# A change to a kernel

A Trainium2 kernel in Tile. Each change is traced through the code before it is run; then its result is given, and at the end why.

## The inputs

From the reference program:

~~~python
D_MODEL = 1024
BATCH = 1
SEQ = 256
DEPTH = 1
CHUNK = 64
Q_BLOCK = 128
MEM_LEN = 256
MEM_HEADS = 4
MEM_DIM = D_MODEL // MEM_HEADS
FOX_DIM = 64
FOX_W = D_MODEL // 4
FOX_HEADS = FOX_W // FOX_DIM
DIFF_QK_DIM = 32
DIFF_V_DIM = 2 * DIFF_QK_DIM
DIFF_W = D_MODEL // 4
DIFF_HEADS = DIFF_W // DIFF_V_DIM
HGRN_DIM = 128
HGRN_W = D_MODEL - FOX_W - DIFF_W
HGRN_HEADS = HGRN_W // HGRN_DIM
MIX_W = FOX_W + DIFF_W + HGRN_W
IN_SIZES = (FOX_W, FOX_W, FOX_W, FOX_HEADS, DIFF_W, DIFF_W, DIFF_W, HGRN_W, HGRN_W, HGRN_W, HGRN_W)
IN_W = sum(IN_SIZES)
N_EXPERTS = 16
N_GROUPS = 4
EXPERTS_PER_GROUP = N_EXPERTS // N_GROUPS
TOP_K = 2
EXPERT_FF = D_MODEL // 2
ALPHA = (2 * DEPTH) ** 0.25
BETA = (8 * DEPTH) ** -0.25
LN_EPS = 1e-5
kernel_name = 'hybrid_fox_diff_hgrn2_moe_encoder'
_drawn_inputs = setup_inputs
def setup_inputs(seed: int = 0) -> dict:
    key = jax.random.key(seed)
    ks = jax.random.split(key, 26)
    f32 = jnp.float32
    def nrm(k, shape, scale):
        return jax.random.normal(k, shape, f32) * scale
    d = D_MODEL
    return {
        'x': nrm(ks[0], (BATCH, SEQ, d), 1.0),
        'mem': nrm(ks[1], (BATCH, MEM_LEN, d), 1.0),
        'ln_in_g': 1.0 + nrm(ks[2], (d,), 0.02),
        'ln_in_b': nrm(ks[3], (d,), 0.02),
        'w_in': nrm(ks[4], (DEPTH, d, IN_W), d ** -0.5),
        'fox_fb': jax.random.uniform(ks[5], (DEPTH, FOX_HEADS), f32, 1.0, 3.0),
        'lam_q1': nrm(ks[6], (DEPTH, DIFF_QK_DIM), 0.1),
        'lam_k1': nrm(ks[7], (DEPTH, DIFF_QK_DIM), 0.1),
        'lam_q2': nrm(ks[8], (DEPTH, DIFF_QK_DIM), 0.1),
        'lam_k2': nrm(ks[9], (DEPTH, DIFF_QK_DIM), 0.1),
        'diff_norm_g': 1.0 + nrm(ks[10], (DEPTH, DIFF_V_DIM), 0.02),
        'hgrn_lb': nrm(ks[11], (DEPTH, HGRN_W), 0.1),
        'hgrn_norm_g': 1.0 + nrm(ks[12], (DEPTH, HGRN_DIM), 0.02),
        'w_out': nrm(ks[13], (DEPTH, MIX_W, d), BETA * MIX_W ** -0.5),
        'mem_wq': nrm(ks[14], (DEPTH, d, d), d ** -0.5),
        'mem_wk': nrm(ks[15], (DEPTH, d, d), d ** -0.5),
        'mem_wv': nrm(ks[16], (DEPTH, d, d), d ** -0.5),
        'mem_wo': nrm(ks[17], (DEPTH, d, d), BETA * d ** -0.5),
        'router_w': nrm(ks[18], (d, N_EXPERTS), d ** -0.5),
        'router_b': nrm(ks[19], (N_EXPERTS,), 0.01),
        'w1': nrm(ks[20], (DEPTH, N_EXPERTS, d, EXPERT_FF), d ** -0.5),
        'w3': nrm(ks[21], (DEPTH, N_EXPERTS, d, EXPERT_FF), d ** -0.5),
        'w2': nrm(ks[22], (DEPTH, N_EXPERTS, EXPERT_FF, d), BETA * EXPERT_FF ** -0.5),
        'ln_g': 1.0 + nrm(ks[23], (DEPTH, 3, d), 0.02),
        'ln_b': nrm(ks[24], (DEPTH, 3, d), 0.02),
    }
def setup_inputs(seed=0):
    import zlib
    import numpy as np
    out = dict(_drawn_inputs(seed))
    spreads = {}
    factors = {'lam_q1': 2.692,
     'lam_k1': 2.687,
     'lam_k2': 8.0,
     'diff_norm_g': 3.487,
     'hgrn_norm_g': 3.507}
    for name, (base, spread) in spreads.items():
        noise = np.random.default_rng([zlib.crc32(name.encode()), seed]).standard_normal(out[name].shape)
        drawn = base * np.exp(spread * noise) if base else spread * noise
        out[name] = jnp.asarray(drawn.astype(out[name].dtype))
    for name, factor in factors.items():
        out[name] = (out[name] * factor).astype(out[name].dtype)
    return out
~~~

## The kernel

This version passes the check below. Parts that the changes do not touch are left out, as marked.

~~~python
import math
from contextlib import ExitStack
import concourse.bass as bass
import concourse.tile as tile
from concourse import mybir
from concourse.masks import make_identity
from concourse._compat import with_exitstack
F32 = mybir.dt.float32
F32R = mybir.dt.float32r
BF = mybir.dt.bfloat16
I32 = mybir.dt.int32
AF = mybir.ActivationFunctionType
OP = mybir.AluOpType
AX = mybir.AxisListType
PSUM = bass.MemoryType.PSUM
P = 128
T = 256
D = 1024
KT = 8
# ... lines 20 to 22 left out
ALPHA = 2.0 ** 0.25
IALPHA = 1.0 / ALPHA
EPS = 1e-5
LAM_INIT = 0.2
NEG = -1e30
SLOT = 8 * 260
# ... lines 29 to 37 left out
):
    nc = tc.nc
    V, S, G, TE = nc.vector, nc.scalar, nc.gpsimd, nc.tensor
    def tap(name, ap):
        if dbg is not None and name in dbg:
            nc.sync.dma_start(dbg[name], ap)
    x, mem, w_in, w_out = x[0], mem[0], w_in[0], w_out[0]
    mem_wq, mem_wk, mem_wv, mem_wo = mem_wq[0], mem_wk[0], mem_wv[0], mem_wo[0]
    w1, w3, w2 = w1[0], w3[0], w2[0]
    out = out[0]
    const = ctx.enter_context(tc.tile_pool(name="const", bufs=1))
    small = ctx.enter_context(tc.tile_pool(name="small", bufs=4))
    keep = ctx.enter_context(tc.tile_pool(name="keep", bufs=1))
    ringa = ctx.enter_context(tc.tile_pool(name="ringa", bufs=1))
    p1 = ctx.enter_context(tc.tile_pool(name="p1", bufs=4, space=PSUM))
    p2 = ctx.enter_context(tc.tile_pool(name="p2", bufs=2, space=PSUM))
    xa_ctx = ExitStack()
# ... lines 55 to 61 stand in the diff
    def ring():
        pool, tag = slots[ring_pos[0] % len(slots)]
        ring_pos[0] += 1
        slot_n[0] += 1
        return pool.tile([P, SLOT], F32, tag=tag, name=f"w_{slot_n[0]}")
# ... lines 67 to 73 stand in the diff
    def ps1(name):
        cnt[0] += 1
        return p1.tile([P, 512], F32, tag="p1", name=f"{name}_{cnt[0]}")
    def ps2(name):
        cnt[0] += 1
        return p2.tile([P, 1024], F32, tag="p2", name=f"{name}_{cnt[0]}")
    xz = keep.tile([P, 2, D], F32, tag="xz", name="xz")
    for tb in range(2):
        nc.sync.dma_start(xz[:, tb, :], x[tb * P:(tb + 1) * P, :])
# ... lines 83 to 88 left out
    S.dma_start(vecs[65:66, 0:64], diff_norm_g)
    S.dma_start(vecs[65:66, 64:128], diff_norm_g)
    def load_w(src, c0, n):
        t = ring()
        nc.sync.dma_start(
            t[:, :KT * n].rearrange("p (k n) -> p k n", k=KT),
# ... lines 95 to 100 stand in the diff
    make_identity(nc, identb)
    epsc = const.tile([P, 2], F32, tag="epsc", name="epsc")
    G.memset(epsc[:, 0:1], EPS)
    G.memset(epsc[:, 1:2], EPS * IALPHA * IALPHA)
    rowU = mix.tile([P, 2, P], F32, tag="rowU", name="rowU")
    G.memset(rowU, 1.0)
    G.affine_select(out=rowU[:, 0, :], in_=rowU[:, 0, :], compare_op=OP.is_ge, fill=0.0,
                    base=0, pattern=[[1, P]], channel_multiplier=-1)
    rowG = mix.tile([P, 2, P], F32, tag="rowG", name="rowG")
    G.memset(rowG, 8.0)
    G.affine_select(out=rowG[:, 1, :], in_=rowG[:, 1, :], compare_op=OP.is_gt, fill=0.0,
# ... lines 112 to 115 left out
        G.affine_select(out=foxm[:, i, 1, :], in_=foxm[:, i, 1, :], compare_op=OP.is_ge,
                        fill=NEG, base=0, pattern=[[-1, P]], channel_multiplier=1)
    dfm = mix.tile([P, 3, P], BF, tag="dfm", name="dfm")
# ... lines 119 to 121 left out
    LEVELS = [128, 64, 32, 16, 8, 4, 2]
    lmask = {}
    for B in LEVELS:
# ... lines 125 to 128 left out
        G.affine_select(out=m, in_=m, compare_op=OP.is_ge, fill=0.0, base=0,
                        pattern=[[-B, P // B], [0, B]], channel_multiplier=1)
        G.affine_select(out=m, in_=m, compare_op=OP.is_ge, fill=0.0, base=h - 1,
                        pattern=[[B, P // B], [0, B]], channel_multiplier=-1)
        lmask[B] = m.rearrange("p a b -> p (a b)")
    ones_seg = mix.tile([P, 8, 64], BF, tag="ones_seg", name="ones_seg")
# ... lines 135 to 138 left out
    G.affine_select(out=strict[:, 0, :], in_=strict[:, 0, :], compare_op=OP.is_gt, fill=0.0,
                    base=0, pattern=[[1, P]], channel_multiplier=-1)
    iota1 = const.tile([P, CAP], F32, tag="iota1", name="iota1")
    G.iota(iota1, pattern=[[1, CAP]], base=1, channel_multiplier=0,
           allow_small_or_imprecise_dtypes=True)
    tiew = const.tile([P, 4], F32, tag="tiew", name="tiew")
    G.iota(tiew, pattern=[[-1, 4]], base=4, channel_multiplier=0,
           allow_small_or_imprecise_dtypes=True)
    iota16 = const.tile([P, NE], F32, tag="iota16", name="iota16")
    G.iota(iota16, pattern=[[1, NE]], base=0, channel_multiplier=0,
           allow_small_or_imprecise_dtypes=True)
# ... lines 150 to 154 left out
    fb = const.tile([P, 4], F32, tag="fb", name="fb")
    G.dma_start(fb, fox_fb.to_broadcast([P, 4]))
    lamv = const.tile([P, 4, 32], F32, tag="lamv", name="lamv")
# ... lines 158 to 163 left out
    dg8 = const.tile([P, 1], F32, tag="dg8", name="dg8")
# ... lines 165 to 169 left out
    def bcast_rows(ln, gb):
        for i in range(2):
            src = (ln_in_g, ln_in_b)[i].unsqueeze(0) if ln < 0 else (ln_g, ln_b)[i][0, ln:ln + 1, :]
            row = keep.tile([1, D], F32, tag="row", name=f"row{ln}_{i}")
            G.dma_start(row, src)
            G.partition_broadcast(gb[:, i, :], row)
        return gb
    def rsqrt(dst, v, eps_ap, eps, n):
        l = sm([P, n], "rs_l")
        S.activation(l, v, AF.Ln, bias=eps_ap)
        S.activation(dst, l, AF.Exp, scale=-0.5)
        a = sm([P, n], "rs_a")
        V.scalar_tensor_tensor(a, v, eps, dst, op0=OP.add, op1=OP.mult)
# ... lines 183 to 190 left out
        mv = sm([P, 2], "mv")
# ... lines 192 to 195 left out
    def do_split(full, a, k0, k1, c0, c1):
        hi, lo = a
        S.copy(hi[:, k0:k1, c0:c1], full)
        V.tensor_sub(lo[:, k0:k1, c0:c1], full, hi[:, k0:k1, c0:c1].bitcast(F32))
    def to_T(src, ln, a, tb, full=None, raw=False):
        ps = ps2("tr")
        for kt in range(KT):
            TE.transpose(ps[:, kt * P:(kt + 1) * P], src[:, kt * P:(kt + 1) * P], ident)
        c0, c1 = tb * P, (tb + 1) * P
        for half in range(2):
            k0, k1 = half * 4, half * 4 + 4
            if full is None:
                cnt[0] += 1
                f = xa.tile([P, 4, P], F32, tag="tf", name=f"tf_{cnt[0]}", bufs=2)
            else:
                f = full[:, k0:k1, c0:c1]
            if raw:
                i = ps[:, half * 512:(half + 1) * 512].rearrange("p (k t) -> p k t", k=4)
                if half == 0:
                    S.copy(f, i)
                else:
                    V.tensor_copy(f, i)
            else:
                for kt in range(k0, k1):
                    if half == 0:
                        S.activation(f[:, kt - k0, :], ps[:, kt * P:(kt + 1) * P], AF.Identity,
                                     scale=gcol(ln, kt), bias=bcol(ln, kt))
                    else:
                        V.tensor_scalar(f[:, kt - k0, :], ps[:, kt * P:(kt + 1) * P],
                                        gcol(ln, kt), bcol(ln, kt), op0=OP.mult, op1=OP.add)
            if a is not None:
                do_split(f, a, k0, k1, c0, c1)
    def split_w(wt):
        t, n = wt
        cnt[0] += 1
        wh = xa.tile([P, SLOT], F32R, tag="wh", name=f"wh_{cnt[0]}", bufs=2)
        wl = xa.tile([P, SLOT], F32R, tag="wl", name=f"wl_{cnt[0]}", bufs=2)
        for half in range(2):
            sl = slice(half * 4 * n, (half + 1) * 4 * n)
            S.copy(wh[:, sl], t[:, sl])
            V.tensor_sub(wl[:, sl], t[:, sl], wh[:, sl].bitcast(F32))
        return tuple(a[:, :KT * n].rearrange("p (k n) -> p k n", k=KT) for a in (wh, wl))
    def proj_a(o, w, cb, a):
        wh, wl = w
        ah, al = a
        c = slice(cb * P, (cb + 1) * P)
        for kt in range(KT):
            TE.matmul(o, wh[:, kt, c], ah[:, kt, :], start=(kt == 0), stop=False)
# ... lines 244 to 266 stand in the diff
        to_T(z, -1, hT, tb)
# ... lines 268 to 330 stand in the diff
    A01 = hA[:, 1024:1536].rearrange("p (n t) -> p n t", n=4)
    G.memset(hA[:, :1024], 0.0)
    def bc(ap, n):
        return ap.to_broadcast(list(ap.shape[:-1]) + [n])
    def apply_level(Sps, mask):
        V.copy_predicated(A, mask.bitcast(mybir.dt.int16).unsqueeze(1).to_broadcast([P, 8, P]),
                          Sps.rearrange("p (n t) -> p n t", n=8))
    def level_x(B):
        X = w6(f"X{B}")[:, :1024]
        cf = hc.rearrange("p a t -> p (a t)")
        hB = B // 2
        xv = X.rearrange("p (n b) -> p n b", b=B)
        cv = cf.rearrange("p (n b) -> p n b", b=B)
        kv = hk.rearrange("p a t -> p (a t)").rearrange("p (n b) -> p n b", b=B)
# ... lines 345 to 355 stand in the diff
            s01 = sm([P, 4, 1], "s01")
            V.tensor_add(s01, cv[:, :, 63:64], cv[:, :, 127:128])
            V.tensor_sub(xv[:, :, :64], bc(s01, 64), cv[:, :, :64])
            V.tensor_sub(xv[:, :, 64:128], bc(cv[:, :, 127:128], 64), cv[:, :, 64:128])
            V.tensor_copy(xv[:, :, 128:192], cv[:, :, 128:192])
            V.tensor_add(xv[:, :, 192:256], cv[:, :, 192:256], bc(cv[:, :, 191:192], 64))
            S.activation(X, X, AF.Exp)
# ... lines 363 to 388 stand in the diff
            if tb == 0:
                TE.matmul(po[:, c], A[:, 2 * n, :], hv[:, 0, c], start=True, stop=True)
            else:
                TE.matmul(po[:, c], A01[:, n, :], hv[:, 0, c], start=True, stop=False)
                TE.matmul(po[:, c], A[:, 2 * n + 1, :], hv[:, 1, c], start=False, stop=True)
        sq = w6("hsq")
        ss = sm([P, 4], "hss")
        pov = po.rearrange("p (n d) -> p n d", n=4)
        S.activation(sq[:, :512], po, AF.Square, scale=math.sqrt(1.0 / 128))
        V.reduce_sum(ss, sq[:, :512].rearrange("p (n d) -> p n d", n=4), axis=AX.X)
        rs = sm([P, 4], "hrs")
        rsqrt(rs, ss, epsc[:, 0:1], EPS, 4)
        yo = sq[:, 512:1024]
        V.tensor_mul(yo.rearrange("p (n d) -> p n d", n=4), pov, bc(rs.unsqueeze(2), P))
        V.tensor_mul(yo, yo, hgs[:, tb, :])
        pt = ps1("hyT")
        for n in range(4):
# ... lines 406 to 439 stand in the diff
        nm = sm([P, nh], name + "nm")
        V.tensor_scalar_mul(nm, mx, -scale)
        se = sm([P, nh], name + "se")
        for i in range(nh):
            S.activation(dst_view[:, i], ps_view[:, i], AF.Exp, scale=scale,
                         bias=nm[:, i:i + 1], accum_out=se[:, i:i + 1])
# ... lines 446 to 454 stand in the diff
        banks = [psl[:, par * 512:par * 512 + 2 * ns] for par in range(2)]
        for par in range(2):
            bv = banks[par]
            mrhs = foxm[:, :, 1, :] if tb == 0 else foxm.rearrange("p a b t -> p (a b t)")
            TE.matmul(bv if tb else bv.rearrange("p (a t) -> p a t", a=2), identb, mrhs,
                      start=True, stop=False)
        for pr in range(2):
            for par in range(2):
                rows = slice(64 * par, 64 * par + 64)
                TE.matmul(banks[par][:, pr * ns:(pr + 1) * ns], fq[rows, pr, tq], fk[rows, pr, :ns],
                          start=False, stop=False)
        for pr in range(2):
            for par in range(2):
                hd = 2 * pr + par
# ... lines 469 to 477 left out
        psv = psl.rearrange("p (a c) -> p a c", a=2)[:, :, :2 * ns].rearrange(
            "p a (b s) -> p a b s", b=2)
        mx = sm([P, 2, 2], "fmx")
        V.reduce_max(mx, psv, axis=AX.X)
# ... lines 482 to 485 left out
        for hh in range(4):
            S.activation(pv[:, hh, :], psv[:, hh // 2, hh % 2, :], AF.Exp, scale=0.125,
                         bias=nm[:, hh:hh + 1], accum_out=se[:, hh:hh + 1])
        r = sm([P, 4], "fr")
        V.reciprocal(r, se)
        for hh in range(4):
            V.tensor_scalar(pv[:, hh, :], pv[:, hh, :], r[:, hh:hh + 1], None, op0=OP.mult)
        for sb in range(tb + 1):
            pt = ps1("fpt")
            for hh in range(4):
                TE.transpose(pt[:, hh * P:(hh + 1) * P], pv[:, hh, sb * P:(sb + 1) * P], ident)
            ptv = pt.rearrange("p (h t) -> p h t", h=4)
            if sb == 0:
# ... lines 499 to 582 stand in the diff
        S.activation(rs, rs, AF.Exp, scale=-0.5)
        V.tensor_mul(a, ms, rs)
# ... lines 585 to 647 stand in the diff
        for hd in range(4):
            for kk in range(2):
                TE.matmul(psl[:, hd * 256:(hd + 1) * 256], qT[:, 2 * hd + kk, tq],
                          kT[:, 2 * hd + kk, :], start=(kk == 0), stop=(kk == 1))
        pv = Pm[:, 4 * tb:4 * tb + 4, :]
        r = softmax_rows(psl.rearrange("p (h s) -> p h s", h=4), pv, 4, 1.0 / 16, "m")
        for hd in range(4):
            V.tensor_scalar(pv[:, hd, :], pv[:, hd, :], r[:, hd:hd + 1], None, op0=OP.mult)
        for sb in range(2):
            pt = ps1("mpt")
            for hd in range(4):
# ... lines 659 to 663 left out
        for g in range(2):
            pa = ps1("ma")
            for dd in range(4):
                d = 4 * g + dd
                for sb in range(2):
                    TE.matmul(pa[:, dd * P:(dd + 1) * P], mv[:, sb, d * P:(d + 1) * P],
                              PmT[:, tb, sb, d // 2, :], start=(sb == 0), stop=(sb == 1))
            cnt[0] += 1
            f = xa.tile([P, 4, P], F32, tag="tf", name=f"tf_{cnt[0]}", bufs=2)
            if g == 0:
                S.copy(f, pa.rearrange("p (k t) -> p k t", k=4))
# ... lines 675 to 681 stand in the diff
    scores = sm([P, 2, NE], "scores")
    lg = ps1("lg")
    for tb in range(2):
        ln_norm(xz[:, tb, :], 1, EPSA)
        to_T(xz[:, tb, :], 1, None, tb, full=h2T)
        rp = ps1("rp")
        for g in range(4):
            for k2 in range(2):
                kt = 2 * g + k2
                TE.matmul(rp[32 * g:32 * g + 32, :P], rw[:, kt, :], h2T[:, kt, tb * P:(tb + 1) * P],
                          start=(k2 == 0), stop=(k2 == 1), tile_position=(0, 32 * g))
        rs = xa.tile([P, 4, P], F32, tag="tf", name=f"rs_{tb}", bufs=2)[:, 0, :]
# ... lines 694 to 696 left out
        V.reduce_sum(z, lg[:, tb * P:(tb + 1) * P].rearrange("p (g e) -> p e g", g=4)[:, :NE, :],
                     axis=AX.X)
        S.activation(z, z, AF.Exp, scale=-1.0)
# ... lines 700 to 717 left out
    V.tensor_tensor(t1, t1, t2, op=OP.max)
# ... lines 719 to 721 left out
    V.reduce_max(gm, gs, axis=AX.X)
    V.tensor_tensor(t1, gs, bc(gm.unsqueeze(2), 4), op=OP.is_ge)
    V.tensor_mul(t1, t1, tiew.unsqueeze(1).to_broadcast([P, 2, 4]))
    V.reduce_max(gm, t1, axis=AX.X)
    V.tensor_tensor(t2, t1, bc(gm.unsqueeze(2), 4), op=OP.is_equal)
# ... lines 727 to 730 left out
    V.tensor_tensor(mskg, bg, bc(t2.unsqueeze(3), 4), op=OP.mult)
    V.tensor_tensor(mskg, mskg, bc(ing.unsqueeze(3), 4), op=OP.add)
# ... lines 733 to 735 left out
    for tb in range(2):
# ... lines 737 to 747 left out
    V.reduce_sum(gsum, oh, axis=AX.X)
    V.reciprocal(gsum, gsum)
    V.tensor_tensor(gate, oh, bc(gsum.unsqueeze(2), NE), op=OP.mult)
# ... lines 751 to 753 left out
    pp = ps1("pos")
# ... lines 755 to 758 left out
    TE.matmul(pp[:, 2 * NE:3 * NE], strict[:, 1, :], selb[:, 1, :], start=False, stop=True)
    pos = const.tile([P, 2, NE], F32, tag="pos", name="pos")
    V.scalar_tensor_tensor(pos, pp[:, :2 * NE].rearrange("p (b e) -> p b e", b=2), 1.0, sel,
                           op0=OP.add, op1=OP.mult)
    cmax = sm([P, 1], "cmax")
# ... lines 764 to 769 stand in the diff
        ws = []
        for src in (w1, w3):
            for c in range(2):
                t = ring()
                tv = t[:, :2048].rearrange("p (k n) -> p k n", k=4)
                nc.sync.dma_start(tv, src[e, 512 * c:512 * c + 512, :].rearrange(
                    "(k p) n -> p k n", p=P))
                ws.append(tv)
# ... lines 778 to 783 left out
    def mt_tile(shape, name, bufs, dt=F32):
        cnt[0] += 1
        return moe.tile(shape, dt, tag=name, name=f"{name}_{cnt[0]}", bufs=bufs)
    for pr in range(NE // 2):
# ... lines 788 to 790 left out
        for tb in range(2):
# ... lines 792 to 797 left out
        for kt in range(KT):
# ... lines 799 to 802 left out
        for kt in range(KT):
            if kt < 4:
                S.activation(xgT[:, kt, :], xg[:, kt * P:(kt + 1) * P], AF.Identity,
                             scale=gcol(1, kt), bias=bcol(1, kt))
# ... lines 807 to 809 left out
        for ee in range(2):
# ... lines 811 to 842 left out
            for tb in range(2):
                cp = ps2("cp")
                for half in range(2):
                    rows = slice(64 * half, 64 * half + 64)
# ... lines 847 to 850 left out
    with tc.If(rv > CAP):
# ... lines 852 to 854 left out
        for tb in range(2):
# ... lines 856 to 862 left out
        V.tensor_scalar(go, pos, float(CAP), None, op0=OP.is_gt)
        V.tensor_mul(go, go, gate)
        V.tensor_scalar_mul(go, go, IALPHA)
        for e in range(NE):
            ws = load_expert(e)
            for tb in range(2):
# ... lines 869 to 878 left out
                tp = ps1("ohT")
                for c in range(4):
                    TE.transpose(tp[:, c * P:(c + 1) * P], hid[:, c * P:(c + 1) * P], ident)
                hT4 = mt_tile([P, 512], "ysb", 2)
                V.tensor_copy(hT4, tp)
                yp = ps2("oy")
                for half in range(2):
                    for kt in range(4):
                        TE.matmul(yp[:, half * 512:half * 512 + 512], hT4[:, kt * P:(kt + 1) * P],
                                  ws[4 + kt // 2][:, kt % 2, half * 512:half * 512 + 512],
# ... lines 889 to 894 stand in the diff
        ln_norm(z, 1, EPSA)
        V.tensor_mul(z, z, gb[:, 0, :])
        V.tensor_add(z, z, gb[:, 1, :])
        nc.sync.dma_start(out[tb * P:(tb + 1) * P, :], z)
_INS = ['x', 'mem', 'ln_in_g', 'ln_in_b', 'w_in', 'fox_fb', 'lam_q1', 'lam_k1', 'lam_q2', 'lam_k2',
        'diff_norm_g', 'hgrn_norm_g', 'w_out', 'mem_wq', 'mem_wk', 'mem_wv', 'mem_wo',
        'router_w', 'router_b', 'w1', 'w3', 'w2', 'ln_g', 'ln_b']
_OUTS = [((1, 256, 1024), 'float32')]
def kernel(**inputs):
# ... lines 904 to 910 left out
    for name in _INS:
        a = _np.ascontiguousarray(inputs[name])
        arrays[f"in_{name}_dram"] = a
        args.append(nc.dram_tensor(f"in_{name}_dram", a.shape, _mybir.dt.from_np(a.dtype), kind="ExternalInput").ap())
    for i, (shape, dtype) in enumerate(_OUTS):
        dt = _mybir.dt.from_np(_np.dtype(dtype))
        args.append(nc.dram_tensor(f"out_{i}_dram", shape, dt, kind="ExternalOutput").ap())
# ... lines 918 to 922 left out
~~~

## The check

Each version is built for the chip and then run in the instruction-level simulator with its race detector on. The run must end, and the outputs must be finite and agree with the reference within bounds. A version can fail by a data race, a semaphore race, a deadlock, NaN or inf, wrong values, a read of memory that it has not written, or a refusal by the build. The simulator fills memory that was never written with NaN and refuses most reads of bytes that still belong to an earlier tile. Tile gives a tile its slot at its first write; tiles of one tag take their slots in the order in which the code first writes them, while other ready work may be reordered; a deadlock over slots is found when the kernel is built. The race detector takes semaphore waits and drains, with what follows from them, as order. Queue order serves between TensorE's matmuls and transposes, except in the row-tile case below; on another engine it does not order a compute instruction's write after an earlier compute instruction's read, whatever the distance. It also counts as data races, when nothing orders them, two engines on one PSUM bank and 32-partition quadrant, reads included; two matmuls from different row tiles of one tiling mode into one bank and quadrant; and two Pool instructions in which different Q7 cores both read or both write the same 16 partitions, the cores being counted from each operand's start partition. A wait on an engine's compute instruction covers its earlier compute instructions. Most reads of SBUF or PSUM bytes last written under another tensor's name are refused, padding included.

## Change 1, to the kernel above

~~~diff
--- before.py
+++ after.py
@@ -55,7 +55,7 @@
     xa = xa_ctx.enter_context(tc.tile_pool(name="xa", bufs=1))
     mix_ctx = ExitStack()
     mix = mix_ctx.enter_context(tc.tile_pool(name="mix", bufs=1, side="right"))
-    NA = 4
+    NA = 3
     slots = [(ringa, f"wa{i}") for i in range(NA)]
     ring_pos = [0]
     slot_n = [0]
@@ -67,7 +67,7 @@
     cnt = [0]
     def t8(dt=F32):
         cnt[0] += 1
-        return xa.tile([P, KT, T], dt, tag="t8", name=f"t8_{cnt[0]}", bufs=6)
+        return xa.tile([P, KT, T], dt, tag="t8", name=f"t8_{cnt[0]}", bufs=7)
     def sm(shape, name, dt=F32):
         cnt[0] += 1
         return small.tile(shape, dt, tag=f"sm_{'_'.join(map(str, shape))}_{dt}", name=f"{name}_{cnt[0]}")
@@ -95,6 +95,7 @@
             src[:, c0:c0 + n].rearrange("(k p) n -> p k n", p=P),
         )
         return t, n
+    S.preload_act_table_set("natural_log_exp_and_others")
     ident = const.tile([P, P], F32, tag="ident", name="ident")
     make_identity(nc, ident)
     identb = const.tile([P, P], BF, tag="identb", name="identb")
@@ -244,23 +245,185 @@
             TE.matmul(o, wh[:, kt, c], al[:, kt, :], start=False, stop=False)
         for kt in range(KT):
             TE.matmul(o, wl[:, kt, c], ah[:, kt, :], start=False, stop=(kt == KT - 1))
-    def proj_b(o, w, tb, a):
+    def proj_b(o, w, tb, a, order=range(KT)):
         wh, wl = w
         ah, al = a
         c = slice(tb * P, (tb + 1) * P)
-        for kt in range(KT):
-            TE.matmul(o, ah[:, kt, c], wh[:, kt, :], start=(kt == 0), stop=False)
+        order = list(order)
+        for kt in order:
+            TE.matmul(o, ah[:, kt, c], wh[:, kt, :], start=(kt == order[0]), stop=False)
             TE.matmul(o, al[:, kt, c], wh[:, kt, :], start=False, stop=False)
-        for kt in range(KT):
-            TE.matmul(o, ah[:, kt, c], wl[:, kt, :], start=False, stop=(kt == KT - 1))
+        for kt in order:
+            TE.matmul(o, ah[:, kt, c], wl[:, kt, :], start=False, stop=(kt == order[-1]))
+    LOGEXP, SILU = "natural_log_exp_and_others", "silu_and_others"
+    def preload(name):
+        tc.keep_in_program_order(S.preload_act_table_set(name))
     def pair():
         return t8(F32R), t8(F32R)
-    W = {}
-    for name, c0 in (("hq0", 1540), ("hq1", 1796)):
-        W[name] = load_w(w_in, c0, 256)
+    jobs = []
+    n_load, n_split = [0], [0]
+    def add_job(src, c0, n, fn):
+        jobs.append([src, c0, n, fn, None])
+    def ahead(loads, splits):
+        while n_load[0] < min(loads, len(jobs)):
+            j = jobs[n_load[0]]
+            j[4] = load_w(*j[:3])
+            n_load[0] += 1
+        while n_split[0] < min(splits, len(jobs)):
+            j = jobs[n_split[0]]
+            j[4] = split_w(j[4])
+            n_split[0] += 1
+    done = [0]
+    def run(n=1):
+        for _ in range(n):
+            i = done[0]
+            ahead(i + 4, i + 2)
+            jobs[i][3](jobs[i][4])
+            done[0] += 1
+    def rows2(t):
+        return t.rearrange("p k t -> p (k t)").rearrange("p (b c) -> p b c", b=2)
+    def job_a(dst, a, evac):
+        def fn(w):
+            ps = ps1("pa")
+            for cb in range(2):
+                proj_a(ps[:, cb * T:(cb + 1) * T], w, cb, a)
+            evac(dst, ps.rearrange("p (a t) -> p a t", a=2))
+        return fn
+    def job_b(dst, a, evac):
+        def fn(w):
+            ps = ps1("pb")
+            for tb in range(2):
+                proj_b(ps[:, tb * 256:(tb + 1) * 256], w, tb, a)
+            evac(dst, ps.rearrange("p (a t) -> p a t", a=2))
+        return fn
+    def silu(dst, src):
+        S.activation(dst, src, AF.Silu)
     hT = pair()
+    memT = pair()
+    kT = t8()
+    hq = mix.tile([P, 4, T], F32, tag="hq", name="hq")
+    hk = mix.tile([P, 4, T], F32, tag="hk", name="hk")
+    hc = mix.tile([P, 4, T], F32, tag="hc", name="hc")
+    hv = mix.tile([P, 2, 512], F32, tag="hv", name="hv")
+    hgs = mix.tile([P, 2, 512], F32, tag="hgs", name="hgs")
+    fq = mix.tile([P, 2, T], F32, tag="fq", name="fq")
+    fk = mix.tile([P, 2, T], F32, tag="fk", name="fk")
+    fv = mix.tile([P, 2, 256], F32, tag="fv", name="fv")
+    dq = mix.tile([P, 2, T], F32, tag="dq", name="dq")
+    dk = mix.tile([P, 2, T], F32, tag="dk", name="dk")
+    dv = mix.tile([P, 2, 256], F32, tag="dv", name="dv")
+    lf = sm([P, 2, 4], "lf")
+    def w6(name, dt=F32):
+        cnt[0] += 1
+        return mix.tile([P, 1536], dt, tag="w6", name=f"{name}_{cnt[0]}", bufs=4)
+    def job_hf(i):
+        def fn(w):
+            ps = ps1("hf")
+            for cb in range(2):
+                proj_a(ps[:, cb * T:(cb + 1) * T], w, cb, hT)
+            if i == 0:
+                preload(LOGEXP)
+            psv = ps.rearrange("p (a t) -> p a t", a=2)
+            t = w6("hfe")
+            e = t[:, :512].rearrange("p (a t) -> p a t", a=2)
+            l = t[:, 512:1024].rearrange("p (a t) -> p a t", a=2)
+            k = hk[:, 2 * i:2 * i + 2, :]
+            S.activation(e, psv, AF.Abs)
+            S.activation(e, e, AF.Exp, scale=-1.0)
+            S.activation(e, e, AF.Ln, bias=1.0)
+            V.scalar_tensor_tensor(l, psv, 0.0, e, op0=OP.min, op1=OP.subtract)
+            V.scalar_tensor_tensor(k, psv, -1.0, l, op0=OP.mult, op1=OP.add)
+            S.activation(k, k, AF.Exp)
+            V.tensor_tensor_scan(hc[:, 2 * i:2 * i + 2, :].rearrange("p a t -> p (a t)"),
+                                 ones_seg.rearrange("p a b -> p (a b)"),
+                                 l.rearrange("p a t -> p (a t)"), 0.0, op0=OP.mult, op1=OP.add)
+        return fn
+    def job_fv(w):
+        for tb in range(2):
+            ps = ps1("fv")
+            proj_b(ps[:, :260], w, tb, hT)
+            V.tensor_copy(fv[:, tb, :], ps[:, :256])
+            V.tensor_add(lf[:, tb, :], ps[:, 256:260], fb)
+        fe = sm([P, 2, 4], "fe")
+        S.activation(fe, lf, AF.Abs)
+        S.activation(fe, fe, AF.Exp, scale=-1.0)
+        S.activation(fe, fe, AF.Ln, bias=1.0)
+        V.scalar_tensor_tensor(lf, lf, 0.0, fe, op0=OP.min, op1=OP.subtract)
+    mv_holder = []
+    def job_mv(i):
+        def fn(w):
+            if not mv_holder:
+                mv_holder.append(rows2(t8()))
+            job_b(mv_holder[0][:, :, 256 * i:256 * i + 256], memT, V.tensor_copy)(w)
+        return fn
+    def job_mk(i):
+        return job_a(kT[:, 2 * i:2 * i + 2, :], memT, S.copy)
+    for i in range(2):
+        add_job(mem_wk, 256 * i, 256, job_mk(i))
+    for i in range(2):
+        add_job(w_in, 1540 + 256 * i, 256, job_a(hq[:, 2 * i:2 * i + 2, :], hT, silu))
+    for i in range(2):
+        add_job(w_in, 3076 + 256 * i, 256, job_b(hgs[:, :, 256 * i:256 * i + 256], hT, silu))
+    for i in range(2):
+        add_job(w_in, 2052 + 256 * i, 256, job_hf(i))
+    for i in range(2):
+        add_job(w_in, 2564 + 256 * i, 256, job_b(hv[:, :, 256 * i:256 * i + 256], hT, V.tensor_copy))
+    add_job(w_in, 0, 256, job_a(fq, hT, S.copy))
+    add_job(w_in, 256, 256, job_a(fk, hT, S.copy))
+    add_job(w_in, 512, 260, job_fv)
+    add_job(w_in, 772, 256, job_a(dq, hT, S.copy))
+    add_job(w_in, 1028, 256, job_a(dk, hT, S.copy))
+    add_job(w_in, 1284, 256, job_b(dv, hT, V.tensor_copy))
+    def res_jobs(wsrc, a, order):
+        zp = []
+        def half(i, tb, w):
+            if not zp:
+                zp.extend([ps2("z0"), ps2("z1")])
+            c = slice(256 * i, 256 * i + 256)
+            proj_b(zp[tb][:, c], w, tb, a, order)
+            V.scalar_tensor_tensor(xz[:, tb, c], zp[tb][:, c], IALPHA, h[:, tb, c],
+                                   op0=OP.mult, op1=OP.add)
+        hold = []
+        def job(i):
+            def fn(w):
+                if i < 2:
+                    half(i, 0, w)
+                    half(i, 1, w)
+                elif i == 2:
+                    half(2, 0, w)
+                    hold.append(w)
+                else:
+                    half(3, 0, w)
+                    half(2, 1, hold[0])
+                    half(3, 1, w)
+            return fn
+        for i in range(4):
+            add_job(wsrc, 256 * i, 256, job(i))
+    for i in range(2, 4):
+        add_job(mem_wk, 256 * i, 256, job_mk(i))
+    yTs, h1T, at, qT = [], [], [], []
+    for i in range(3):
+        add_job(mem_wv, 256 * i, 256, job_mv(i))
+    res_jobs(w_out, yTs, (4, 5, 6, 7, 0, 1, 2, 3))
+    add_job(mem_wv, 768, 256, job_mv(3))
+    def job_mq(i):
+        def fn(w):
+            if not qT:
+                qT.append(t8())
+            job_a(qT[0][:, 2 * i:2 * i + 2, :], h1T, S.copy)(w)
+        return fn
+    for i in range(4):
+        add_job(mem_wq, 256 * i, 256, job_mq(i))
+    res_jobs(mem_wo, at, range(KT))
     h = keep.tile([P, 2, D], F32, tag="h", name="h")
-    gb = bcast_rows(-1, t8().rearrange("p k t -> p (k t)").rearrange("p (b c) -> p b c", b=2))
+    mt = rows2(t8())
+    for tb in range(2):
+        nc.sync.dma_start(mt[:, tb, :], mem[tb * P:(tb + 1) * P, :])
+    ahead(2, 0)
+    for tb in range(2):
+        to_T(mt[:, tb, :], 0, memT, tb, raw=True)
+    ahead(3, 1)
+    gb = bcast_rows(-1, rows2(t8()))
     for tb in range(2):
         z = xz[:, tb, :]
         ln_norm(z, 0, EPS)
@@ -268,63 +431,7 @@
     for tb in range(2):
         G.tensor_mul(h[:, tb, :], xz[:, tb, :], gb[:, 0, :])
         G.tensor_add(h[:, tb, :], h[:, tb, :], gb[:, 1, :])
-    tap("h0", h)
-    hq = mix.tile([P, 4, T], F32, tag="hq", name="hq")
-    hk = mix.tile([P, 4, T], F32, tag="hk", name="hk")
-    hc = mix.tile([P, 4, T], F32, tag="hc", name="hc")
-    hv = mix.tile([P, 2, 512], F32, tag="hv", name="hv")
-    hgs = mix.tile([P, 2, 512], F32, tag="hgs", name="hgs")
-    def w6(name, dt=F32):
-        cnt[0] += 1
-        return mix.tile([P, 1536], dt, tag="w6", name=f"{name}_{cnt[0]}", bufs=4)
-    for i, c0 in ((0, 2564 + 512), (1, 2564 + 512 + 256)):
-        W[f"hg{i}"] = load_w(w_in, c0, 256)
-    for i in range(2):
-        w = split_w(W[f"hq{i}"])
-        ps = ps1("hq")
-        for cb in range(2):
-            proj_a(ps[:, cb * T:(cb + 1) * T], w, cb, hT)
-        S.activation(hq[:, 2 * i:2 * i + 2, :], ps.rearrange("p (a t) -> p a t", a=2), AF.Silu)
-    for i in range(2):
-        w = split_w(W[f"hg{i}"])
-        ps = ps1("hg")
-        for tb in range(2):
-            proj_b(ps[:, tb * 256:(tb + 1) * 256], w, tb, hT)
-        S.activation(hgs[:, :, i * 256:(i + 1) * 256], ps.rearrange("p (a t) -> p a t", a=2), AF.Silu)
-    for i in range(2):
-        W[f"hf{i}"] = load_w(w_in, 2052 + 256 * i, 256)
-    hl = w6("hl")[:, :1024].rearrange("p (a t) -> p a t", a=4)
-    for i in range(2):
-        w = split_w(W[f"hf{i}"])
-        ps = ps1("hf")
-        for cb in range(2):
-            proj_a(ps[:, cb * T:(cb + 1) * T], w, cb, hT)
-        psv = ps.rearrange("p (a t) -> p a t", a=2)
-        e = w6("hfe")[:, :512].rearrange("p (a t) -> p a t", a=2)
-        l = hl[:, 2 * i:2 * i + 2, :]
-        k = hk[:, 2 * i:2 * i + 2, :]
-        S.activation(e, psv, AF.Abs)
-        S.activation(e, e, AF.Exp, scale=-1.0)
-        S.activation(e, e, AF.Ln, bias=1.0)
-        V.scalar_tensor_tensor(l, psv, 0.0, e, op0=OP.min, op1=OP.subtract)
-        V.scalar_tensor_tensor(k, psv, -1.0, l, op0=OP.mult, op1=OP.add)
-        S.activation(k, k, AF.Exp)
-        V.tensor_tensor_scan(hc[:, 2 * i:2 * i + 2, :].rearrange("p a t -> p (a t)"),
-                             ones_seg.rearrange("p a b -> p (a b)"),
-                             l.rearrange("p a t -> p (a t)"), 0.0, op0=OP.mult, op1=OP.add)
-    for i in range(2):
-        W[f"hi{i}"] = load_w(w_in, 2564 + 256 * i, 256)
-    for i in range(2):
-        w = split_w(W[f"hi{i}"])
-        ps = ps1("hi")
-        for tb in range(2):
-            proj_b(ps[:, tb * 256:(tb + 1) * 256], w, tb, hT)
-        V.tensor_copy(hv[:, :, i * 256:(i + 1) * 256], ps.rearrange("p (a t) -> p a t", a=2))
-    tap("hq", hq)
-    tap("hk", hk)
-    tap("hc", hc)
-    tap("hv", hv)
-    tap("hgs", hgs)
+    run(8)
     yT = t8()
     hA = w6("hA")
     A = hA[:, :1024].rearrange("p (n t) -> p n t", n=8)
@@ -345,11 +452,11 @@
         qv = hq.rearrange("p a t -> p (a t)").rearrange("p (n b) -> p n b", b=B)
         if B <= 64:
             mid = cv[:, :, hB - 1:hB]
-            V.tensor_sub(xv[:, :, :hB], bc(mid, hB), cv[:, :, :hB])
-            V.tensor_sub(xv[:, :, hB:], cv[:, :, hB:], bc(mid, hB))
+            G.tensor_sub(xv[:, :, :hB], bc(mid, hB), cv[:, :, :hB])
+            G.tensor_sub(xv[:, :, hB:], cv[:, :, hB:], bc(mid, hB))
             S.activation(X, X, AF.Exp)
         elif B == 128:
-            V.tensor_sub(xv[:, :, :64], bc(cv[:, :, 63:64], 64), cv[:, :, :64])
+            G.tensor_sub(xv[:, :, :64], bc(cv[:, :, 63:64], 64), cv[:, :, :64])
             S.activation(xv[:, :, :64], xv[:, :, :64], AF.Exp)
             S.activation(xv[:, :, 64:], cv[:, :, 64:], AF.Exp)
         else:
@@ -363,26 +470,28 @@
         V.tensor_mul(xv[:, :, :hB], xv[:, :, :hB], kv[:, :, :hB])
         V.tensor_mul(xv[:, :, hB:], xv[:, :, hB:], qv[:, :, hB:])
         return X
-    sp = ps2("Sd")
-    kf, qf = (a.rearrange("p a t -> p (a t)") for a in (hk, hq))
-    for n in range(8):
-        c = slice(n * P, (n + 1) * P)
-        TE.matmul(sp[:, c], kf[:, c], qf[:, c], start=True, stop=True)
-    apply_level(sp, identb)
-    X = level_x(256)
-    sp1 = ps1("S256")
-    for n in range(4):
-        TE.matmul(sp1[:, n * P:(n + 1) * P], X[:, n * T:n * T + P], X[:, n * T + P:(n + 1) * T],
-                  start=True, stop=True)
-    S.copy(A01, sp1.rearrange("p (n t) -> p n t", n=4))
-    for B in LEVELS:
+    def hgrn_diag():
+        sp = ps2("Sd")
+        kf, qf = (a.rearrange("p a t -> p (a t)") for a in (hk, hq))
+        for n in range(8):
+            c = slice(n * P, (n + 1) * P)
+            TE.matmul(sp[:, c], kf[:, c], qf[:, c], start=True, stop=True)
+        apply_level(sp, identb)
+    def hgrn_256():
+        X = level_x(256)
+        sp1 = ps1("S256")
+        for n in range(4):
+            TE.matmul(sp1[:, n * P:(n + 1) * P], X[:, n * T:n * T + P], X[:, n * T + P:(n + 1) * T],
+                      start=True, stop=True)
+        S.copy(A01, sp1.rearrange("p (n t) -> p n t", n=4))
+    def hgrn_level(B):
         X = level_x(B)
         sp = ps2(f"S{B}")
         for n in range(8):
             c = slice(n * P, (n + 1) * P)
             TE.matmul(sp[:, c], X[:, c], X[:, c], start=True, stop=True)
         apply_level(sp, lmask[B])
-    for tb in range(2):
+    def hgrn_out(tb):
         po = ps1("ho")
         for n in range(4):
             c = slice(n * P, (n + 1) * P)
@@ -406,34 +515,6 @@
             TE.transpose(pt[:, n * P:(n + 1) * P], yo[:, n * P:(n + 1) * P], ident)
         V.tensor_scalar(yT[:, 4:8, tb * P:(tb + 1) * P], pt.rearrange("p (n t) -> p n t", n=4),
                         vc[:, 64:65], None, op0=OP.mult)
-    for name, c0, n in (("fq", 0, 256), ("fk", 256, 256), ("fv", 512, 260)):
-        W[name] = load_w(w_in, c0, n)
-    fq = mix.tile([P, 2, T], F32, tag="fq", name="fq")
-    fk = mix.tile([P, 2, T], F32, tag="fk", name="fk")
-    fv = mix.tile([P, 2, 256], F32, tag="fv", name="fv")
-    for name, dst in (("fq", fq), ("fk", fk)):
-        w = split_w(W[name])
-        ps = ps1(name)
-        for cb in range(2):
-            proj_a(ps[:, cb * T:(cb + 1) * T], w, cb, hT)
-        S.copy(dst, ps.rearrange("p (a t) -> p a t", a=2))
-    w = split_w(W["fv"])
-    lf = sm([P, 2, 4], "lf")
-    for tb in range(2):
-        ps = ps1("fv")
-        proj_b(ps[:, :260], w, tb, hT)
-        V.tensor_copy(fv[:, tb, :], ps[:, :256])
-        V.tensor_add(lf[:, tb, :], ps[:, 256:260], fb)
-    fe = sm([P, 2, 4], "fe")
-    S.activation(fe, lf, AF.Abs)
-    S.activation(fe, fe, AF.Exp, scale=-1.0)
-    S.activation(fe, fe, AF.Ln, bias=1.0)
-    V.scalar_tensor_tensor(lf, lf, 0.0, fe, op0=OP.min, op1=OP.subtract)
-    tap("lf", lf)
-    L = w6("L").rearrange("p (h a t) -> p h a t", h=4, a=3)
-    for hd in range(4):
-        V.tensor_scalar(L[:, hd, 0:2, :], rowU, lf[:, 0, hd:hd + 1], None, op0=OP.mult)
-        V.tensor_scalar(L[:, hd, 2, :], rowU[:, 0, :], lf[:, 1, hd:hd + 1], None, op0=OP.mult)
     def softmax_rows(ps_view, dst_view, nh, scale, name):
         mx = sm([P, nh], name + "mx")
         V.reduce_max(mx, ps_view, axis=AX.X)
@@ -446,9 +527,18 @@
         r = sm([P, nh], name + "r")
         V.reciprocal(r, se)
         return r
-    PT0 = w6("PT0")[:, :1024].rearrange("p (h t) -> p h t", h=4)
-    PT1 = w6("PT1")[:, :512].rearrange("p (h t) -> p h t", h=4)
-    for tb in range(2):
+    fox = {}
+    def fox_bias():
+        L = w6("L").rearrange("p (h a t) -> p h a t", h=4, a=3)
+        for hd in range(4):
+            G.tensor_scalar(L[:, hd, 0:2, :], rowU, lf[:, 0, hd:hd + 1], None, op0=OP.mult)
+            G.tensor_scalar(L[:, hd, 2, :], rowU[:, 0, :], lf[:, 1, hd:hd + 1], None, op0=OP.mult)
+        fox["L"] = L
+        PT = w6("PT")
+        fox["PT0"] = PT[:, :1024].rearrange("p (h t) -> p h t", h=4)
+        fox["PT1"] = PT[:, 1024:1536].rearrange("p (h t) -> p h t", h=4)
+    def fox_block(tb):
+        L, PT0, PT1 = fox["L"], fox["PT0"], fox["PT1"]
         ns = P * (tb + 1)
         psl = ps2("fl")
         tq = slice(tb * P, (tb + 1) * P)
@@ -499,84 +589,77 @@
                 S.copy(PT0[:, :, tq], ptv)
             else:
                 V.tensor_copy(PT1, ptv)
-    for pr in range(2):
-        py = ps1("fy")
-        for par in range(2):
-            hd, hh = 2 * pr + par, 2 * par + pr
-            o = py[64 * par:64 * par + 64, :T]
-            TE.matmul(o, fv[:, 0, hd * 64:(hd + 1) * 64], PT0[:, hh, :], start=True, stop=False)
-            TE.matmul(o[:, P:T], fv[:, 1, hd * 64:(hd + 1) * 64], PT1[:, hh, :],
-                      start=False, stop=True)
-        V.tensor_copy(yT[:, pr, :], py[:, :T])
-    for name, c0 in (("dq", 772), ("dk", 1028), ("dv", 1284)):
-        W[name] = load_w(w_in, c0, 256)
-    dq = mix.tile([P, 2, T], F32, tag="dq", name="dq")
-    dk = mix.tile([P, 2, T], F32, tag="dk", name="dk")
-    dv = mix.tile([P, 2, 256], F32, tag="dv", name="dv")
-    for name, dst in (("dq", dq), ("dk", dk)):
-        w = split_w(W[name])
-        ps = ps1(name)
-        for cb in range(2):
-            proj_a(ps[:, cb * T:(cb + 1) * T], w, cb, hT)
-        S.copy(dst, ps.rearrange("p (a t) -> p a t", a=2))
-    w = split_w(W["dv"])
-    ps = ps1("dv")
-    for tb in range(2):
-        proj_b(ps[:, tb * 256:(tb + 1) * 256], w, tb, hT)
-    V.tensor_copy(dv, ps.rearrange("p (a t) -> p a t", a=2))
-    lp = sm([P, 2, 32], "lp")
-    V.tensor_mul(lp[:, 0, :], lamv[:, 0, :], lamv[:, 1, :])
-    V.tensor_mul(lp[:, 1, :], lamv[:, 2, :], lamv[:, 3, :])
-    ls = sm([P, 2], "ls")
-    V.reduce_sum(ls, lp, axis=AX.X)
-    S.activation(ls, ls, AF.Exp)
-    lam = sm([P, 1], "lam")
-    V.scalar_tensor_tensor(lam, ls[:, 0:1], LAM_INIT, ls[:, 1:2], op0=OP.add, op1=OP.subtract)
+    def fox_out():
+        PT0, PT1 = fox["PT0"], fox["PT1"]
+        for pr in range(2):
+            py = ps1("fy")
+            for par in range(2):
+                hd, hh = 2 * pr + par, 2 * par + pr
+                o = py[64 * par:64 * par + 64, :T]
+                TE.matmul(o, fv[:, 0, hd * 64:(hd + 1) * 64], PT0[:, hh, :], start=True, stop=False)
+                TE.matmul(o[:, P:T], fv[:, 1, hd * 64:(hd + 1) * 64], PT1[:, hh, :],
+                          start=False, stop=True)
+            V.tensor_copy(yT[:, pr, :], py[:, :T])
     DSC = 32 ** -0.5
-    blk1 = mix.tile([P, P], F32, tag="blk1", name="blk1")
-    G.memset(blk1, 0.0)
-    for i in range(2):
-        G.memset(blk1[64 * i:64 * i + 64, 64 * i:64 * i + 64], 1.0 / 64)
-    for j in range(2):
+    dst = {}
+    def diff_prep():
+        lp = sm([P, 2, 32], "lp")
+        V.tensor_mul(lp[:, 0, :], lamv[:, 0, :], lamv[:, 1, :])
+        V.tensor_mul(lp[:, 1, :], lamv[:, 2, :], lamv[:, 3, :])
+        ls = sm([P, 2], "ls")
+        V.reduce_sum(ls, lp, axis=AX.X)
+        S.activation(ls, ls, AF.Exp)
+        lam = sm([P, 1], "lam")
+        V.scalar_tensor_tensor(lam, ls[:, 0:1], LAM_INIT, ls[:, 1:2], op0=OP.add, op1=OP.subtract)
+        dst["lam"] = lam
+    def diff_head(hd):
+        lam = dst["lam"]
+        j, hj = hd // 2, hd % 2
+        psl = ps2("dl")
+        for m in range(2):
+            TE.matmul(psl[:, m * 512:m * 512 + 384], identb, dfm.rearrange("p a t -> p (a t)"),
+                      start=True, stop=False)
+        for m in range(2):
+            i = 2 * hj + m
+            rows = slice(32 * i, 32 * i + 32)
+            bv = psl[:, m * 512:m * 512 + 384]
+            TE.matmul(bv[:, 0:128], dq[rows, j, 0:128], dk[rows, j, 0:128],
+                      start=False, stop=False, tile_position=(32 * i, 0))
+            TE.matmul(bv[:, 128:384], dq[rows, j, 128:256], dk[rows, j, :],
+                      start=False, stop=True, tile_position=(32 * i, 0))
+        e = w6("de")[:, :768].rearrange("p (m c) -> p m c", m=2)
+        psv = psl.rearrange("p (m c) -> p m c", m=2)
+        rr = []
+        for tb in range(2):
+            c = slice(0, 128) if tb == 0 else slice(128, 384)
+            rr.append(softmax_rows(psv[:, :, c], e[:, :, c], 2, DSC, f"d{tb}"))
+        for tb in range(2):
+            c = slice(0, 128) if tb == 0 else slice(128, 384)
+            r2 = sm([P, 1], "r2")
+            V.tensor_mul(r2, rr[tb][:, 1:2], lam)
+            V.tensor_scalar(e[:, 1, c], e[:, 1, c], r2, None, op0=OP.mult)
+            V.scalar_tensor_tensor(e[:, 0, c], e[:, 0, c], rr[tb][:, 0:1], e[:, 1, c],
+                                   op0=OP.mult, op1=OP.subtract)
+        dT = w6("dT")[:, :384]
+        pt = ps1("dpt")
+        for q, c0 in enumerate((0, 128, 256)):
+            TE.transpose(pt[:, q * P:(q + 1) * P], e[:, 0, c0:c0 + P], ident)
+        S.copy(dT, pt[:, :384])
         dyp = ps1("dy")
-        for hj in range(2):
-            hd = 2 * j + hj
-            psl = ps2("dl")
-            for m in range(2):
-                i = 2 * hj + m
-                rows = slice(32 * i, 32 * i + 32)
-                bv = psl[:, m * 512:m * 512 + 384]
-                TE.matmul(bv, identb, dfm.rearrange("p a t -> p (a t)"), start=True, stop=False)
-                TE.matmul(bv[:, 0:128], dq[rows, j, 0:128], dk[rows, j, 0:128],
-                          start=False, stop=False, tile_position=(32 * i, 0))
-                TE.matmul(bv[:, 128:384], dq[rows, j, 128:256], dk[rows, j, :],
-                          start=False, stop=True, tile_position=(32 * i, 0))
-            e = w6("de")[:, :768].rearrange("p (m c) -> p m c", m=2)
-            psv = psl.rearrange("p (m c) -> p m c", m=2)
-            rr = []
-            for tb in range(2):
-                c = slice(0, 128) if tb == 0 else slice(128, 384)
-                rr.append(softmax_rows(psv[:, :, c], e[:, :, c], 2, DSC, f"d{tb}"))
-            dT = w6("dT")[:, :384]
-            pt = ps1("dpt")
-            for tb in range(2):
-                c = slice(0, 128) if tb == 0 else slice(128, 384)
-                r2 = sm([P, 1], "r2")
-                V.tensor_mul(r2, rr[tb][:, 1:2], lam)
-                V.tensor_scalar(e[:, 1, c], e[:, 1, c], r2, None, op0=OP.mult)
-                V.scalar_tensor_tensor(e[:, 0, c], e[:, 0, c], rr[tb][:, 0:1], e[:, 1, c],
-                                       op0=OP.mult, op1=OP.subtract)
-            for q, c0 in enumerate((0, 128, 256)):
-                TE.transpose(pt[:, q * P:(q + 1) * P], e[:, 0, c0:c0 + P], ident)
-            S.copy(dT, pt[:, :384])
-            o = dyp[64 * hj:64 * hj + 64, :T]
-            TE.matmul(o, dv[:, 0, hd * 64:(hd + 1) * 64], dT[:, 0:256], start=True, stop=False)
-            TE.matmul(o[:, P:T], dv[:, 1, hd * 64:(hd + 1) * 64], dT[:, 256:384],
-                      start=False, stop=True)
-        sq = w6("dsq")
-        S.activation(sq[:, :T], dyp[:, :T], AF.Square)
+        rows = slice(64 * hj, 64 * hj + 64)
+        o = dyp[rows, :T]
+        TE.matmul(o, dv[:, 0, hd * 64:(hd + 1) * 64], dT[:, 0:256], start=True, stop=False)
+        TE.matmul(o[:, P:T], dv[:, 1, hd * 64:(hd + 1) * 64], dT[:, 256:384],
+                  start=False, stop=True)
+        if hj == 0:
+            dst["y"] = w6("dy")
+        S.copy(dst["y"][rows, :T], o)
+    def diff_norm(j):
+        sq = dst["y"]
+        y, s2 = sq[:, :T], sq[:, 1024:1024 + T]
+        V.tensor_mul(s2, y, y)
         pm = ps1("dms")
-        TE.matmul(pm[:, :T], blk1, sq[:, :T], start=True, stop=True)
+        TE.matmul(pm[:, :T], blk1, s2, start=True, stop=True)
         ms, rs, a = sq[:, 256:512], sq[:, 512:768], sq[:, 768:1024]
         V.tensor_scalar_add(ms, pm[:, :T], EPS)
         S.activation(rs, ms, AF.Ln)
@@ -585,63 +668,76 @@
         V.tensor_mul(a, a, rs)
         V.tensor_scalar(a, a, -0.5, 1.5, op0=OP.mult, op1=OP.add)
         V.tensor_mul(rs, rs, a)
-        V.scalar_tensor_tensor(yT[:, 2 + j, :], dyp[:, :T], dg8, rs, op0=OP.mult, op1=OP.mult)
+        V.scalar_tensor_tensor(yT[:, 2 + j, :], y, dg8, rs, op0=OP.mult, op1=OP.mult)
+    blk1 = mix.tile([P, P], F32, tag="blk1", name="blk1")
+    G.memset(blk1, 0.0)
+    for i in range(2):
+        G.memset(blk1[64 * i:64 * i + 64, 64 * i:64 * i + 64], 1.0 / 64)
+    def split_y(k0):
+        if not yTs:
+            yTs.extend(pair())
+        do_split(yT[:, k0:k0 + 2, :], yTs, k0, k0 + 2, 0, T)
+    hgrn_256()
+    run()
+    hgrn_diag()
+    hgrn_level(128)
+    run()
+    hgrn_level(64)
+    run()
+    hgrn_level(32)
+    hgrn_level(16)
+    run()
+    hgrn_level(8)
+    run()
+    hgrn_level(4)
+    hgrn_level(2)
+    run()
+    hgrn_out(0)
+    fox_bias()
+    run()
+    hgrn_out(1)
+    fox_block(0)
+    run()
+    fox_block(1)
+    diff_prep()
+    run()
+    diff_head(0)
+    fox_out()
+    run()
+    diff_head(1)
+    split_y(4)
+    split_y(6)
+    split_y(0)
+    run()
+    diff_head(2)
+    diff_norm(0)
+    run()
+    diff_head(3)
+    run()
+    diff_norm(1)
+    split_y(2)
     tap("yT", yT)
-    mt = xz
-    memT = pair()
-    for tb in range(2):
-        nc.sync.dma_start(mt[:, tb, :], mem[tb * P:(tb + 1) * P, :])
-        to_T(mt[:, tb, :], 0, memT, tb, raw=True)
-    kT = t8()
-    for i in range(4):
-        w = split_w(load_w(mem_wk, 256 * i, 256))
-        ps = ps1("mk")
-        for cb in range(2):
-            proj_a(ps[:, cb * T:(cb + 1) * T], w, cb, memT)
-        S.copy(kT[:, 2 * i:2 * i + 2, :], ps.rearrange("p (a t) -> p a t", a=2))
-    yTs = pair()
-    for g in range(4):
-        do_split(yT[:, 2 * g:2 * g + 2, :], yTs, 2 * g, 2 * g + 2, 0, T)
     mix_ctx.close()
-    def proj_res(wsrc, a):
-        zp = [ps2("z0"), ps2("z1")]
-        for i in range(4):
-            w = split_w(load_w(wsrc, 256 * i, 256))
-            c = slice(256 * i, 256 * i + 256)
-            for tb in range(2):
-                proj_b(zp[tb][:, c], w, tb, a)
-                V.scalar_tensor_tensor(xz[:, tb, c], zp[tb][:, c], IALPHA, h[:, tb, c],
-                                       op0=OP.mult, op1=OP.add)
     EPSA = EPS * IALPHA * IALPHA
     def residual(ln):
-        gb = bcast_rows(ln, t8().rearrange("p k t -> p (k t)").rearrange("p (b c) -> p b c", b=2))
+        gb = bcast_rows(ln, rows2(t8()))
         for tb in range(2):
             G.tensor_mul(h[:, tb, :], xz[:, tb, :], gb[:, 0, :])
             G.tensor_add(h[:, tb, :], h[:, tb, :], gb[:, 1, :])
-    proj_res(w_out, yTs)
-    h1T = pair()
+    run(4)
+    h1T.extend(pair())
     for tb in range(2):
         ln_norm(xz[:, tb, :], 1, EPSA)
         to_T(xz[:, tb, :], 0, h1T, tb)
+    run()
     residual(0)
     tap("h1", h)
-    mv = t8().rearrange("p k t -> p (k t)").rearrange("p (b c) -> p b c", b=2)
-    for i in range(4):
-        w = split_w(load_w(mem_wv, 256 * i, 256))
-        ps = ps1("mv")
-        for tb in range(2):
-            proj_b(ps[:, tb * 256:(tb + 1) * 256], w, tb, memT)
-        V.tensor_copy(mv[:, :, 256 * i:256 * i + 256], ps.rearrange("p (a t) -> p a t", a=2))
-    qT = t8()
-    for i in range(4):
-        w = split_w(load_w(mem_wq, 256 * i, 256))
-        ps = ps1("mq")
-        for cb in range(2):
-            proj_a(ps[:, cb * T:(cb + 1) * T], w, cb, h1T)
-        S.copy(qT[:, 2 * i:2 * i + 2, :], ps.rearrange("p (a t) -> p a t", a=2))
+    run(4)
+    mv = mv_holder[0]
+    qT = qT[0]
     Pm = t8()
     PmT = t8().rearrange("p k t -> p (k t)").rearrange("p (b s h t) -> p b s h t", b=2, s=2, h=4)
-    at = pair()
+    at.extend(pair())
     for tb in range(2):
         tq = slice(tb * P, (tb + 1) * P)
         psl = ps2("ml")
@@ -675,7 +771,7 @@
             else:
                 V.tensor_copy(f, pa.rearrange("p (k t) -> p k t", k=4))
             do_split(f, at, 4 * g, 4 * g + 4, tb * P, (tb + 1) * P)
-    proj_res(mem_wo, at)
+    run(4)
     n2 = xz
     h2T = t8()
     biased = sm([P, 2, NE], "biased")
@@ -764,6 +860,7 @@
     V.reduce_max(cmax, pp[:, 2 * NE:3 * NE], axis=AX.X)
     cmaxi = const.tile([P, 1], I32, tag="cmaxi", name="cmaxi")
     V.tensor_copy(cmaxi, cmax)
+    preload(SILU)
     NB = 11
     slots[:] = slots + [(moe, f"wb{i}") for i in range(NB)]
     def load_expert(e):
@@ -889,6 +986,7 @@
                                   start=(kt == 0), stop=(kt == 3))
                 V.scalar_tensor_tensor(h[:, tb, :], yp, go[:, tb, e:e + 1], h[:, tb, :],
                                        op0=OP.mult, op1=OP.add)
+    preload(LOGEXP)
     gb = bcast_rows(2, moe.tile([P, 2, D], F32, tag="gb", name="gb2"))
     for tb in range(2):
         z = h[:, tb, :]
~~~

### Trace

1. Hunks in order.
- `NA` 4→3: ring tags wa0..wa2, one slot each.
- `t8` bufs 6→7: +8192 B per partition; the ring loses 8320 B.
- `S.preload_act_table_set` added on ScalarE.
- `proj_b` gains `order`; a job list with `ahead`/`run` (loads i+4, splits i+2; tags wa*, wh, wl); `memT`, `kT`, `mt` move early on tag t8; `res_jobs` holds two p2 tiles.
- Inline projections replaced by `run(8)`.
- `level_x` subtractions in the branches `B <= 64` and `B == 128` move to GpSimd.
- HGRN, fox and diff code become functions; `L` is written by GpSimd; `PT0`/`PT1` share one w6 tile; diff output goes through `dst["y"]` (w6).
- New call order; `mix_ctx.close()` before `run(4)`.
- Two `preload` calls in the MoE part.

2. Job indices: 0-1 mk, 2-3 hq, 4-5 hgs, 6-7 hf, 8-9 hv, 10 fq, 11 fk, 12 fv, 13 dq, 14 dk, 15 dv, 16-17 mk, 18-20 mv, 21-24 w_out, 25 mv3, 26-29 mq, 30-33 wo. `run(8)` does 0-7; the 13 single `run()` calls do 8-20; then 21-24, 25, 26-29, 30-33: 34 jobs. Is a consumer traced before its producer? `hgrn_out(0)` follows job 13 (hv at 8, 9); `fox_bias` follows 12; `diff_head(0)` follows 16 (dv at 15). `yTs`, `h1T`, `at` are filled before jobs 21, 26, 30. Every producer comes first.

3. Ring with 3 slots. `run` at i=0 loads job 3 into wa0, whose holder, job 0, was split by `ahead(3, 1)`. At i=1, load 4 takes wa1 after split 1, traced at i=0. At i=20, load 23 takes wa2, freed by split 20. Loads stop at 33. A load depends only on an earlier-traced split.

4. wh/wl, bufs=2. At `run` i, split i+1 needs the slot of job i-1, whose matmuls are already traced. The exception is `hold.append(w)` at job 23: its weights are read again in job 24 by `half(2, 1, hold[0])`. `run` at i=24 first traces `ahead(28, 26)`: split 25 needs the slot of split 23, since the other is held by split 24. Is this a cycle? Split 25 waits for job 24's matmuls, traced after it. Those need split 24 (traced at i=23), `yTs` and `zp`, none of which depends on split 25. Tile reorders other ready work, and the same-tag write order 23, 24, 25 is kept. Job 24's `V.scalar_tensor_tensor` has no edge from split 25's `V.tensor_sub`. Load 27 (wa0) needs only split 24; load 28 (wa1) needs split 25 and comes at i=25. At i=33 no further split exists. The wait resolves.

5. Tag t8, 7 slots, by first write.
- `mt` 1, `memT` hi/lo 2-3, `gb` 4, `hT` pair 5-6, `kT` 7 (job 0). `mt` frees after its transposes, `gb` after the `G.tensor_add` into `h`: 5 live.
- `yT` at `hgrn_out(0)`: 6. `mv` at job 18: 7 (memT 2, hT 2, kT, yT, mv), but `hT` ends at job 15, so 5.
- `yTs` at `split_y(4)`: 7. `yT` frees at `split_y(2)`: 6.
- `h1T` pair: `yTs` ends at job 24, leaving memT 2, kT, mv; with `h1T` 6.
- Job 25 ends `memT`: 4. `gb` 5, `qT` 6, `Pm` 7 at worst; `gb` and `h1T` free after `residual` and job 29. Then kT, mv, qT, Pm, PmT, `at` pair: 7.
The peak equals the slot count and never passes it.

6. Tag w6, 4 slots. `hA` lives until `hgrn_out(1)`. Levels add one `X` each. `hgrn_out(0)` adds `hsq` (brief). `fox_bias`: `L` written; `PT` is first written in `fox_block(0)`. `hgrn_out(1)`: hA, L, hsq = 3. `fox_block`: L, PT and the source of `pv`; that allocation is in lines left out. With one w6 tile per block this is 3 to 4. `diff_head(0)`: PT, de, dT, dy = 4, L being finished after `fox_block(1)`. `fox_out` frees PT. `diff_head(1)`: dy0, de, dT = 3. `diff_head(2)` is traced before `diff_norm(0)`: dy0, de, dT, dy1 = 4, which fits.

7. The `dst["y"]` handle. `diff_head(0)` sets `dst["y"] = w6("dy")` and writes rows 0:64; `diff_head(1)` writes rows 64:128 of the same tile. The call order is then `diff_head(2)`, `diff_norm(0)`. In `diff_head(2)`, `j, hj = 1, 0`, so `if hj == 0: dst["y"] = w6("dy")` replaces the handle with a new tile and `S.copy(dst["y"][rows, :T], o)` writes only rows 0:64. Does `diff_norm(0)` reach the first tile? It does `sq = dst["y"]`, with no index by `j`, so it takes the second. `V.tensor_mul(s2, y, y)` reads `sq[:, :T]` on all 128 partitions. Rows 64:128 of this tile are written only by `diff_head(3)`, traced later. Tile tracks dependencies from access history, so that later copy is ordered after this read, not before. The name `dst` is the dict here; the `dst` in `job_a`/`job_b` is a parameter and does not interfere.

8. What do those bytes hold? All four w6 slots have been used by then: hfe tiles, `hA`, eight `X` tiles, `hsq`, `L`, `PT`, `de`, `dT`. Each of the latter writes columns 0:256 on all 128 partitions (`dT[:, :384]`, `e[:, :, c]`, `X[:, :1024]`). The first dy tile also wrote both row halves; since no instruction reads it, its slot may be released early, and it is still another name. Rows 64:128, bytes 0..1023, therefore belong to an earlier tile, and the simulator refuses that read rather than yielding NaN. This holds on every schedule. Heads 0 and 1 also never reach `yT[:, 2, :]`, which would be wrong values later.

9. Faults that could come earlier.
- `hA`: `G.memset(hA[:, :1024], 0.0)` precedes `copy_predicated`; `A01` is written in `hgrn_256`.
- GpSimd `tensor_sub` and `tensor_scalar` operands (`hc`, `X`, `rowU`, `lf`, `L`) are all SBUF and start at partition 0, so each Q7 core keeps its own 16 partitions. The Trainium skill (GPSIMD Engine Reference) bars PSUM operands and gives each core a fixed 16-partition share.
- `blk1` memsets: the write at partition 64 counts cores from 64, while `G.memset(blk1, 0.0)` counts from 0. They overlap in bytes, so Tile records a write-after-write dependency on tile `blk1`. The two diagonal blocks cover different partitions.
- `diff_head` matmuls: row tile m=0 writes bank 0 of `psl`, m=1 bank 1; the masks with `start=True` come first, one per bank. Different row tiles of the 32-row mode stay in different banks.
- `dyp` is now one p1 tile per head, read by ScalarE only.
- `half`: `start` on `order[0]`=4, `stop` on 3; groups i=0,1 share a bank and run one after the other, each read by VectorE, which Tile serialises by bank. This comes after step 7 anyway.
- `lf` sits on the `sm` tag of shape [128,2,4] with 4 bufs, together with `fe`; it lives from job 12 to `fox_bias`.
- Space: xa +8192, ringa −8320; `dq`, `dk`, `dv`, `blk1` were in `mix` before. No growth.
- `preload_act_table_set` and `tc.keep_in_program_order`: the Trainium skill does not say how the builder treats them; a refusal there is possible but not shown by the printed lines. The first `preload(LOGEXP)` is in job 6.

10. Weighing. Slot counts for wa*, wh/wl, t8 and w6 close, the tightest being split 25 against `hold[0]`; a build-time deadlock or refusal remains a lesser possibility. The certain fault is `V.tensor_mul(s2, y, y)` in `diff_norm(0)`, reading rows 64:128 of the tile made in `diff_head(2)` before any write under that name. The forecast is a refused read of bytes still held by an earlier w6 tile, met before any output is compared.

Verdict before the run: it reads memory that it has not written, or goes out of bounds (chance of passing: 2 in 100).

### Result

The version read memory that it had not written, or went out of bounds.

~~~text
RuntimeError: Attempt to read data for sbuf tensor dy_180_1915 (id: 215) accessed memory that's potentially conflicting with
  - dT_157_1795 (line 318, id: 196)
~~~

## Trying a fix

Step 7 found it. The refused `dy_180` is the w6 tile created in `diff_head(2)`, which `diff_norm(0)` reads through the replaced handle; rows 64:128 still hold `dT_157` of `diff_head(1)`. The repair keeps one handle per `j`, so the new call order stays.

~~~diff
--- before.py
+++ after.py
@@ -653,8 +653,8 @@
                   start=False, stop=True)
         if hj == 0:
-            dst["y"] = w6("dy")
-        S.copy(dst["y"][rows, :T], o)
+            dst["y", j] = w6("dy")
+        S.copy(dst["y", j][rows, :T], o)
     def diff_norm(j):
-        sq = dst["y"]
+        sq = dst["y", j]
         y, s2 = sq[:, :T], sq[:, 1024:1024 + T]
         V.tensor_mul(s2, y, y)
~~~

`diff_norm(0)` now reads the tile whose halves heads 0 and 1 wrote, and `diff_norm(1)` that of heads 2 and 3. The first dy tile lives longer: with `de`, `dT` and the second dy, w6 reaches exactly four slots, and each release hangs on work traced earlier, so no deadlock is expected. No space is added. A race or wrong value in the later jobs, hidden until now, is the remaining risk. Chance of passing: 87 in 100.

The patched version passed the check.

The run confirms the per-`j` handle: build, race detector and outputs passed; the patched version was not run on a chip. This cures the fault, adds no order and gives up no part of the change. "w6 reaches exactly four slots" counts names: inside `diff_head(2)` the transposes have finished with `de` before `dT` is written, so four are never needed at once there. `dst["lam"]` is set only once and needs no mending.

## Why change 1 failed

The rule that decides is the check's: most reads of SBUF or PSUM bytes last written under another tensor's name are refused, and this one was. The message names no instruction; `V.tensor_mul(s2, y, y)` is the likely reader, being the first read of any `dy` tile. Before the change one body per `j` made and used its own `dyp` and `sq`, so no later pair could rebind them.

A chip would be harmed (not run): by the code, `yT[:, 2, :]` would be built from head 2 and stale rows instead of heads 0 and 1.

The trace in hindsight. Step 7 decided it by following the rebound handle into `diff_norm(0)`; step 8 listed `dT` among the earlier holders.

Step 5 is false in one place: it puts `mv` before `yTs` and counts 5 live t8 tiles at job 18. `split_y(4)` is traced before job 18, so the `yTs` pair is written first (6 live) and `mv` makes 7; the peak of 7 stands.

Step 6 rested on the left-out allocation of `pv`; step 9 left the `preload` calls open. The first run reached the simulator, so the build accepted them, and split 25 against `hold[0]` and the t8 and w6 slots gave no deadlock. The patched version passed, so the wrong values that step 8 expected in `yT[:, 2, :]`, which the first run did not reach, would have had the same cause, and the check found no other fault behind it.

To carry over. When a loop body is split into functions whose calls are interleaved across iterations, follow each shared handle through the call order and check that no producer rebinds it before the previous iteration's consumer reads it.
